# A change to a kernel

A Trainium2 kernel in raw Bass. Each change is traced through the code before it is run; then its result is given, and at the end why.

## The inputs

From the reference program:

~~~python
D_MODEL = 1024
BATCH = 1
SEQ = 512
DEPTH = 2
N_EVEN = (DEPTH + 1) // 2
N_ODD = DEPTH // 2
D_FF = 256 * ((8 * D_MODEL // 3 + 255) // 256)
NORM_EPS = 1e-6
SC_WIDTH = D_MODEL // 2
SC_KERNEL = 3
ATT_HEAD_DIM = 64
ATT_HEADS = D_MODEL // 128
ATT_WIDTH = ATT_HEADS * ATT_HEAD_DIM
IDX_HEADS = D_MODEL // 128
IDX_DIM = ATT_HEAD_DIM
TOPK_MAX = 256
Q_BLOCK = 128
EV_MIX_WIDTH = SC_WIDTH + ATT_WIDTH
EV_PROJ = 3 * SC_WIDTH + 3 * ATT_WIDTH + IDX_HEADS * IDX_DIM + IDX_DIM + IDX_HEADS
DN_HEAD_DIM = 128
DN_HEADS = D_MODEL // 128
DN_WIDTH = DN_HEADS * DN_HEAD_DIM
DN_KERNEL = 4
CHUNK = 64
OD_PROJ = 4 * DN_WIDTH + 2 * DN_HEADS
ROPE_THETA = 500000.0
ROPE_DIM = ATT_HEAD_DIM // 4
kernel_name = "hybrid_conv_dsa_gdn_macaron"
_drawn_inputs = setup_inputs
def setup_inputs(seed: int = 0) -> dict:
    key = jax.random.key(seed)
    ks = jax.random.split(key, 16)
    f32 = jnp.float32
    def nrm(k, shape, fan_in):
        return jax.random.normal(k, shape, f32) * fan_in ** -0.5
    x = jax.random.normal(ks[0], (BATCH, SEQ, D_MODEL), f32)
    positions = jnp.broadcast_to(jnp.arange(SEQ, dtype=jnp.int32), (BATCH, SEQ))
    norm_gain = 1.0 + 0.02 * jax.random.normal(ks[1], (DEPTH, 3, D_MODEL), f32)
    ffn_w_gate = nrm(ks[2], (DEPTH, 2, D_MODEL, D_FF), D_MODEL)
    ffn_w_up = nrm(ks[3], (DEPTH, 2, D_MODEL, D_FF), D_MODEL)
    ffn_w_down = nrm(ks[4], (DEPTH, 2, D_FF, D_MODEL), D_FF)
    ev_w_in = nrm(ks[5], (N_EVEN, D_MODEL, EV_PROJ), D_MODEL)
    ev_conv_w = nrm(ks[6], (N_EVEN, SC_KERNEL, SC_WIDTH), SC_KERNEL)
    ev_w_out = nrm(ks[7], (N_EVEN, EV_MIX_WIDTH, D_MODEL), EV_MIX_WIDTH)
    od_w_in = nrm(ks[8], (N_ODD, D_MODEL, OD_PROJ), D_MODEL)
    od_conv_w = nrm(ks[9], (N_ODD, DN_KERNEL, 3 * DN_WIDTH), DN_KERNEL)
    od_a_log = jnp.log(jax.random.uniform(ks[10], (N_ODD, DN_HEADS), f32, 1.0, 16.0))
    dt = jnp.exp(jax.random.uniform(ks[11], (N_ODD, DN_HEADS), f32, math.log(1e-3), math.log(1e-1)))
    od_dt_bias = dt + jnp.log(-jnp.expm1(-dt))
    od_o_gain = 1.0 + 0.02 * jax.random.normal(ks[12], (N_ODD, DN_HEAD_DIM), f32)
    od_w_out = nrm(ks[13], (N_ODD, DN_WIDTH, D_MODEL), DN_WIDTH)
    final_gain = 1.0 + 0.02 * jax.random.normal(ks[14], (D_MODEL,), f32)
    return {"x": x, "positions": positions, "norm_gain": norm_gain,
            "ffn_w_gate": ffn_w_gate, "ffn_w_up": ffn_w_up, "ffn_w_down": ffn_w_down,
            "ev_w_in": ev_w_in, "ev_conv_w": ev_conv_w, "ev_w_out": ev_w_out,
            "od_w_in": od_w_in, "od_conv_w": od_conv_w, "od_a_log": od_a_log,
            "od_dt_bias": od_dt_bias, "od_o_gain": od_o_gain, "od_w_out": od_w_out,
            "final_gain": final_gain}
def setup_inputs(seed=0):
    import zlib
    import numpy as np
    out = dict(_drawn_inputs(seed))
    spreads = {}
    factors = {}
    for name, (base, spread) in spreads.items():
        noise = np.random.default_rng([zlib.crc32(name.encode()), seed]).standard_normal(out[name].shape)
        drawn = base * np.exp(spread * noise) if base else spread * noise
        out[name] = __import__('jax').numpy.asarray(drawn.astype(out[name].dtype))
    for name, factor in factors.items():
        out[name] = (out[name] * factor).astype(out[name].dtype)
    return out
~~~

## The kernel

This version passes the check below. Parts that the changes do not touch are left out, as marked.

~~~python
from contextlib import ExitStack
import numpy as np
import concourse.bass as bass
from concourse import mybir
F32 = mybir.dt.float32
F32R = mybir.dt.float32r
I32 = mybir.dt.int32
ALU = mybir.AluOpType
ACT = mybir.ActivationFunctionType
P = 128
D = 1024
T = 512
KT = D // P
TT = T // P
# ... lines 15 to 19 left out
HEADS = 8
HD = 64
TOPK = T // 4
ROUNDS = TOPK // 8
LEVELS = 7
NEG = -3.0e38
MARK = -3.3e38
# ... lines 27 to 33 stand in the diff
EVO_N, EVO_S = EV_N + len(EV_UNITS), EV_S + len(EV_UNITS)
F1_N, F1_S = EVO_N + KT, EVO_S + KT
F2_N, F2_S = F1_N + FFN_UNITS, F1_S + FFN_STEPS
OD_N, OD_S = F2_N + FFN_UNITS, F2_S + FFN_STEPS
ODO_N, ODO_S = OD_N + len(OD_UNITS), OD_S + len(OD_UNITS)
# ... lines 39 to 44 left out
GU2 = GU1 + 2 * FT
OD0 = GU2 + 2 * FT
ODO0 = OD0 + len(OD_UNITS)
# ... lines 48 to 54 stand in the diff
            return HALF * P
    return KT * P
def ev_extras():
# ... lines 58 to 71 left out
ATT_STEPS = {"logits": 0, "scale": 2, "turn": 4, "values": 6}
def attention_slots():
    slots = len(EV_UNITS) * KT - ATT_SLOT - max(ATT_STEPS.values())
    out = {}
    for q in range(Q_ITEMS):
        for step, at in ATT_STEPS.items():
            out.setdefault(ATT_SLOT + q * slots // Q_ITEMS + at, []).append((step, q))
# ... lines 79 to 92 stand in the diff
    for g in range(HEADS):
        for behind, chain in ((2, CHAIN2), (1, CHAIN1)):
            for name, at in chain.items():
# ... lines 96 to 100 left out
LN_EXP, SILU = "natural_log_exp_and_others", "silu_and_others"
ACCS = KT - 1
HALF0 = KT * P // 2
# ... lines 104 to 111 stand in the diff
    return (0, 2, 3, 5)[f]
def half_blocks(m, level, odd):
    s = 2 ** (level - 1)
# ... lines 115 to 117 left out
def pi_parts(value, count, bits=7):
    parts = []
    for _ in range(count):
        scale = 2.0 ** (np.floor(np.log2(value)) - bits + 1)
        parts.append(float(np.floor(value / scale) * scale))
        value -= parts[-1]
    return parts
def program(nc, A, out):
    with ExitStack() as ctx:
        def sem(name):
            return ctx.enter_context(nc.semaphore(name))
        def sb(name, shape, dt=F32):
            return nc.alloc_sbuf_tensor(name, [P] + shape, dt)
        x = sb("x", [KT, T])
        h_at = (nc.sbuf_base + 31) // 32 * 32
        h_hi, h_lo = sb("h_hi", [KT, T], F32R), sb("h_lo", [KT, T], F32R)
        y_feat = nc.alloc_sbuf_tensor_at("y_feat", [P, KT, T], F32, offset=h_at)
        y_out = nc.alloc_sbuf_tensor_at("y_out", [P, KT, T], F32, offset=h_at + KT * T * 4)
        raw = sb("raw", [4, HALF * P])
        w_hi, w_lo = sb("w_hi", [2, HALF * P], F32R), sb("w_lo", [2, HALF * P], F32R)
        consts = sb("consts", [len(CONSTS), P])
# ... lines 139 to 141 left out
        silu_g = sb("silu_g", [2, T])
        act_f = sb("act_f", [2, T])
        sq = sb("sq", [2, T])
# ... lines 145 to 147 left out
        const = {name: consts[:, i, :] for i, name in enumerate(CONSTS)}
        region = nc.sbuf_base
        region0 = (region + 31) // 32 * 32
# ... lines 151 to 161 left out
        a_hi, a_lo = ffn("a_hi", [FT, T], F32R), ffn("a_lo", [FT, T], F32R)
        ev = Plan()
        emix_hi, emix_lo = ev("emix_hi", [KT, T], F32R), ev("emix_lo", [KT, T], F32R)
        iq, qT, kT = ev("iq", [4, T]), ev("qT", [4, T]), ev("kT", [4, T])
        ik = ev("ik", [T])
        vtok = ev("vtok", [TT, 4, P])
        y_f = iq
        cosT, sinT = ev("cosT", [T]), ev("sinT", [T])
        roped_in = hf
        cbuf, ubuf = ev("cbuf", [T]), ev("ubuf", [T])
        score = ev("score", [TT - 1, T])
        relu_s = ev("relu_s", [2, T])
        probs = silu_g
# ... lines 175 to 180 left out
        od = Plan()
        omix_hi, omix_lo = od("omix_hi", [KT, T], F32R), od("omix_lo", [KT, T], F32R)
        o_n = nc.alloc_sbuf_tensor_at("o_n", [P, KT, T], F32, offset=region0 + KT * T * 4)
        qc, kc, vc = (od(n, [2, T]) for n in ("qc", "kc", "vc"))
        kn = od("kn", [TT, P])
        g_b = kn
        e_row = od("e_row", [TT, P])
        dec_t, dec_a = od("dec_t", [TT, P]), od("dec_a", [TT, P])
# ... lines 189 to 199 stand in the diff
        g_tok, g_cum = od("g_tok", [TT, HEADS]), od("g_cum", [TT, HEADS])
        beta, beg = od("beta", [TT, HEADS]), od("beg", [TT, HEADS])
        ba_tok = od("ba_tok", [TT, 2 * HEADS])
        gt1, gt2 = od("gt1", [TT, HEADS]), od("gt2", [TT, HEADS])
        alog, dtb = od("alog", [HEADS]), od("dtb", [HEADS])
        od_conv = od("od_conv", [3 * HEADS, 4])
# ... lines 206 to 211 stand in the diff
        x_in = [sem(f"x_in{k}") for k in range(KT)]
        half_in, half_hi, half_lo = sem("half_in"), sem("half_hi"), sem("half_lo")
        raw_in = [sem(f"raw_in{i}") for i in range(4)]
        hi_ready, lo_ready, unit_done, evac = sem("hi_ready"), sem("lo_ready"), sem("unit_done"), sem("evac")
        sq_ready, acc_done, sum_done, rstd_ready = sem("sq_ready"), sem("acc_done"), sem("sum_done"), sem("rstd_ready")
        hhi_ready, h_ready, y_made = sem("hhi_ready"), sem("h_ready"), sem("y_made")
        gate_scaled, silu_done, a_scaled = sem("gate_scaled"), sem("silu_done"), sem("a_scaled")
        ahi_ready, a_ready = sem("ahi_ready"), sem("a_ready")
        act_seq, dve_seq = sem("act_seq"), sem("dve_seq")
        ev_in, conv_in, od_in = sem("ev_in"), sem("conv_in"), sem("od_in")
        ang_ready, trig_ready = sem("ang_ready"), sem("trig_ready")
        rot_done, cos_part, roped = sem("rot_done"), sem("cos_part"), sem("roped")
        idx_mm, relu_done, idx_added = sem("idx_mm"), sem("relu_done"), sem("idx_added")
        y_conv, emhi, emix_ready = sem("y_conv"), sem("emhi"), sem("emix_ready")
        logit_mm, masked, exp_done = sem("logit_mm"), sem("masked"), sem("exp_done")
        arcp_ready, probs_ready = sem("arcp_ready"), sem("probs_ready")
        turned, probsT_ready, pv_done, y_taken = sem("turned"), sem("probsT_ready"), sem("pv_done"), sem("y_taken")
        conv_done, act_done, state_mm = sem("conv_done"), sem("act_done"), sem("state_mm")
        ba_turned, ba_tok_in, gate_exp = sem("ba_turned"), sem("ba_tok_in"), sem("gate_exp")
        g_ready, gcum_mm, g_cum_in = sem("g_ready"), sem("gcum_mm"), sem("g_cum_in")
# ... lines 232 to 238 stand in the diff
        o_sq, o_sum, o_rstd, on_ready = (sem(n) for n in ("o_sq", "o_sum", "o_rstd", "on_ready"))
        gated, ohi, omix_ready = sem("gated"), sem("ohi"), sem("omix_ready")
        qdec_ready, e_row_ready = sem("qdec_ready"), sem("e_row_ready")
        stored, y_scaled_v, y_scaled_p = sem("stored"), sem("y_scaled_v"), sem("y_scaled_p")
        block = ctx.enter_context(nc.Block())
# ... lines 244 to 246 left out
        @block.sync
        def _(sp):
            def load(n, src, i=0):
                if n >= 4:
                    sp.wait_ge(lo_ready, n - 3 + 4 * i)
                sp.dma_start(raw[:, n % 4, 0:unit_width(n)], src).then_inc(raw_in[n % 4], 16)
            def ffn_loads(f, first=0):
# ... lines 254 to 256 left out
                with sp.Fori(1, 2 * FT // 4) as i:
                    for u in range(4):
                        row = i * 4 + (row0 + u)
                        sp.wait_ge(lo_ready, i * 4 + (n0 + u - 3))
                        sp.dma_start(raw[:, (n0 + u) % 4, 0:KT * P],
                                     A["w8"][bass.ds(row, 1)].rearrange("a p c -> (a p) c")).then_inc(raw_in[(n0 + u) % 4], 16)
                with sp.Fori(0, 2 * KT // 4) as i:
                    for u in range(4):
                        n = n0 + 2 * FT + u
                        row = i * 4 + (f * 2 * KT + u)
                        sp.wait_ge(lo_ready, i * 4 + (n - 3))
                        sp.dma_start(raw[:, n % 4, :],
                                     A["wd"][bass.ds(row, 1)].rearrange("a p c -> (a p) c")).then_inc(raw_in[n % 4], 16)
            sp.dma_start(x[:, 0, :], A["x"][:, 0, :]).then_inc(x_in[0], 16)
            sp.dma_start(raw[:, 0, 0:HALF0], A["w8"][GU_ROW[0]][:, 0:HALF0]).then_inc(half_in, 16)
            sp.dma_start(x[:, 1, :], A["x"][:, 1, :]).then_inc(x_in[1], 16)
            sp.dma_start(raw[:, 0, HALF0:KT * P], A["w8"][GU_ROW[0]][:, HALF0:KT * P]).then_inc(raw_in[0], 16)
            for k in range(2, KT):
                sp.dma_start(x[:, k, :], A["x"][:, k, :]).then_inc(x_in[k], 16)
            load(1, A["w8"][GU_ROW[0] + 1])
            sp.dma_start(consts[:], A["consts"]).then_inc(consts_in, 16)
            load(2, A["w8"][GU_ROW[0] + 2])
            load(3, A["w8"][GU_ROW[0] + 3])
            sp.dma_start(freq[:], A["freq"]).then_inc(ev_in, 16)
            sp.dma_start(hf[:, 1, :].bitcast(I32), A["pos"].broadcast_to([P, T])).then_inc(ev_in, 16)
# ... lines 282 to 284 left out
            sp.wait_ge(evac, FFN_STEPS)
            sp.dma_start(ev_conv[:], A["ev_conv"]).then_inc(conv_in, 16)
# ... lines 287 to 292 left out
            sp.wait_ge(evac, OD_S)
            sp.dma_start(alog[:], A["alog"].broadcast_to([P, HEADS])).then_inc(od_in, 16)
            sp.dma_start(dtb[:], A["dtb"].broadcast_to([P, HEADS])).then_inc(od_in, 16)
            sp.dma_start(od_conv[:], A["od_conv"]).then_inc(od_in, 16)
# ... lines 297 to 302 stand in the diff
                sp.dma_start(out[m * P:(m + 1) * P, :], y_out[:, m, :]).then_inc(stored, 16)
            sp.wait_ge(stored, 16 * KT)
        @block.tensor
        def _(pe):
            def unit(n, bank, k0, acts, first, last, i=0, between=None, wait_k=None):
                pe.wait_ge(lo_ready, n + 1 + 4 * i)
                tiles_n = unit_width(n) // P
                for k in range(tiles_n):
# ... lines 311 to 317 left out
                    ins = pe.matmul(bank, wl, hi, start=False, stop=last and k == tiles_n - 1)
                    if k == tiles_n - 1:
                        ins.then_inc(unit_done, 1)
# ... lines 321 to 331 left out
            def square_sum(r):
# ... lines 333 to 335 left out
                pe.matmul(misc[:, 0, :], const["ones"], sq_acc[:], start=True, stop=True).then_inc(sum_done, 1)
            def first_unit(r, n, bank):
# ... lines 338 to 345 left out
                for k in range(KT):
                    pe.wait_ge(h_ready, 8 * r + k + 1)
                    ins = pe.matmul(bank, w_hi[:, n % 2, k * P:(k + 1) * P], h_lo[:, k, :], start=False,
                                    stop=k == KT - 1)
                ins.then_inc(unit_done, 1)
# ... lines 351 to 395 left out
            def ev_side_pe(u):
                kind, m = EV_UNITS[u]
                if kind == "ik":
# ... lines 399 to 402 left out
                    for t in range(TT):
                        ins = pe.matmul(misc[:, 2, t * HEADS:(t + 1) * HEADS], roped_in[:, 0, t * P:(t + 1) * P],
                                        const["ident"][:, HD:HD + HEADS], start=True, stop=True)
                    ins.then_inc(rot_done, 1)
# ... lines 407 to 411 left out
                elif kind == "v":
                    pe.wait_ge(evac, EV_S + u + 1)
                    pe.wait_ge(roped, u)
                    for t in range(TT):
                        ins = pe.transpose(misc[:, 0, t * P:(t + 1) * P], roped_in[:, u % 2, t * P:(t + 1) * P],
                                           const["ident"])
                    ins.then_inc(rot_done, 1)
# ... lines 419 to 429 left out
            def att_turn(q):
# ... lines 431 to 434 left out
                for c in range(b + 1):
                    ins = pe.transpose(misc[:, 2, c * P:(c + 1) * P], probs[:, q % 2, c * P:(c + 1) * P], const["ident"])
                ins.then_inc(turned, 1)
            def att_pv(q):
# ... lines 439 to 442 left out
                for c in range(b + 1):
                    ins = pe.matmul(misc[r, 3, 0:P], vtok[:, c, h // 2, r.start:r.stop], probsT[:, q % 2, c, :],
                                    start=c == 0, stop=c == b)
                ins.then_inc(pv_done, 1)
# ... lines 447 to 472 left out
            def prep_pe(j):
                if j == 2:
                    pe.wait_ge(evac, OD_S + 1)
                    pe.wait_ge(rstd_ready, 5)
                    for t in range(TT):
                        ins = pe.matmul(misc[:, 0, t * 16:(t + 1) * 16], hf[:, 0, t * P:(t + 1) * P],
                                        const["ident"][:, 0:16], start=True, stop=True)
                    ins.then_inc(ba_turned, 1)
                if j == 12:
                    pe.wait_ge(g_ready, 1)
                    pe.matmul(misc[:, 1, 0:TT * HEADS], const["tri"], g_tok[:].rearrange("p t h -> p (t h)"),
                              start=True, stop=True).then_inc(gcum_mm, 1)
            def each(dst, lhs, rhs, cut=lambda m: m):
                for t in range(TT):
                    ins = pe.matmul(cut(dst[:, t, :]), lhs[:, t, :], cut(rhs[:, t, :]), start=True, stop=True)
                return ins
# ... lines 489 to 546 stand in the diff
                    if g >= 1:
                        pe.wait_ge(o_rstd, g)
                    each(X[1], k_beg[:, i], u_inv[:, i]).then_inc(w_mm, 1)
                elif name[:3] == "new":
# ... lines 551 to 555 left out
                    ins = pe.matmul(X[1][:, t, :], u_inv[:, i, t, :], v_beta[:, i, t, :], start=True, stop=t == 0)
                    if t:
                        ins = pe.matmul(X[1][:, t, :], neg_w[:, t, :], state[:, t % 2, :], start=False, stop=True)
                    ins.then_inc(vnew_mm, 1)
                elif name[:3] == "out":
                    t = int(name[3:])
                    pe.wait_ge(vnew_ready, TT * g + t + 1)
                    if t == 0:
                        pe.wait_ge(qdec_ready, g + 1)
# ... lines 565 to 569 left out
                    if t:
                        pe.matmul(X[0][:, t, :], state[:, t % 2, :], q_dec[:, i, t, :], start=True, stop=False)
                    pe.matmul(X[0][:, t, :], v_new[:, t % 2, :], intra_t[:, i, t, :], start=t == 0, stop=True)\
                        .then_inc(out_mm, 1)
                elif name == "osum":
                    pe.wait_ge(o_sq, g + 1)
                    pe.matmul(prod[:, 3, :], const["ones"], sq_acc[:], start=True, stop=True).then_inc(o_sum, 1)
# ... lines 577 to 596 left out
            pe.matmul(misc[:, 0, :], const["ones"], sq[:, 1, :], start=False, stop=True).then_inc(sum_done, 1)
        @block.scalar
        def _(act):
            seq = [0]
            def link(ins):
                seq[0] += 1
                ins.then_inc(act_seq, 1)
                act.wait_ge(act_seq, seq[0])
# ... lines 605 to 622 left out
            def square(r, m):
                if m >= 2:
                    act.wait_ge(acc_done, ACCS * r + max(m - 2, 1))
                act.activation(sq[:, m % 2, :], x[:, m, :], ACT.Square).then_inc(sq_ready, 1)
# ... lines 627 to 630 left out
            def ffn_act(f):
                n0, s0 = FFN_AT[f]
                def pair(i, tail=False, peeled=False):
                    for u in range(4):
# ... lines 635 to 647 left out
                        else:
                            act.wait_ge(gate_scaled, FT * f + u // 2 + 1 + 2 * sem_i)
                            act.activation(silu_g[:, s % 2, :], silu_g[:, s % 2, :], ACT.Silu).then_inc(silu_done, 1)
# ... lines 651 to 737 left out
            def prep_act(j):
                if j == 4:
                    act.wait_ge(ba_tok_in, 1)
                    act.activation(beta[:], ba_tok[:, :, 0:HEADS], ACT.Exp, scale=-1.0).then_inc(gate_exp, 1)
# ... lines 742 to 745 left out
                if j == 14:
                    act.wait_ge(g_cum_in, 1)
                    act.activation(beg[:], g_cum[:], ACT.Exp).then_inc(gate_exp, 1)
# ... lines 749 to 762 stand in the diff
                elif name == "decay":
# ... lines 764 to 769 stand in the diff
                    act.activation(dec_t[:], dec_t[:], ACT.Exp)
# ... lines 771 to 777 stand in the diff
                    act.activation(neg_w[:], X[1], ACT.Copy, scale=-1.0).then_inc(w_ready, 1)
                elif name == "osquare":
                    act.wait_ge(out_mm, TT * (g + 1))
                    act.activation(sq_acc[:], prod[:, 1, :], ACT.Square).then_inc(o_sq, 1)
# ... lines 782 to 785 left out
            for u in range(1, len(OD_UNITS) + 1):
                kind, h = OD_UNITS[u - 1]
                for k in range(KT):
# ... lines 789 to 793 left out
                        split(OD_N + u + 1)
                    if k == 2 and kind == "z":
                        act.wait_ge(evac, OD_S + u)
# ... lines 797 to 802 stand in the diff
                        act.wait_ge(conv_done, u - 1)
                        act.activation(dst, dst, ACT.Silu).then_inc(act_done, 1)
            for m in range(KT):
# ... lines 806 to 809 left out
        @block.vector
        def _(dve):
            seq = [0]
            def link(ins):
                seq[0] += 1
                ins.then_inc(dve_seq, 1)
                dve.wait_ge(dve_seq, seq[0])
            def split(n, i=0):
# ... lines 818 to 821 left out
                dve.tensor_tensor(w_lo[:, n % 2, 0:w], raw[:, n % 4, 0:w], w_hi[:, n % 2, 0:w].bitcast(F32),
                                  ALU.subtract).then_inc(lo_ready, 1)
            def lo(r, m):
                dve.wait_ge(hhi_ready, 8 * r + m + 1)
                dve.scalar_tensor_tensor(h_lo[:, m, :], x[:, m, :], gains[:, r, m:m + 1], h_hi[:, m, :].bitcast(F32),
                                         ALU.mult, ALU.subtract).then_inc(h_ready, 1)
# ... lines 828 to 900 left out
            for k in range(2):
                a = slice(k * HALF0, (k + 1) * HALF0)
                dve.wait_ge((half_hi, hi_ready)[k], 1)
                ins = dve.tensor_tensor(w_lo[:, 0, a], raw[:, 0, a], w_hi[:, 0, a].bitcast(F32), ALU.subtract)
                ins.then_inc((half_lo, lo_ready)[k], 1)
# ... lines 906 to 909 left out
            def ev_extra_dve(items):
                for kind, b, j in items:
                    w = (b + 1) * P
                    if kind == "idx":
# ... lines 914 to 916 left out
                        if j == 0:
                            ins = dve.tensor_scalar(score[:, b - 1, 0:w], relu_s[:, q % 2, 0:w], wcol, None, ALU.mult)
                        else:
                            ins = dve.scalar_tensor_tensor(score[:, b - 1, 0:w], relu_s[:, q % 2, 0:w], wcol,
                                                           score[:, b - 1, 0:w], ALU.mult, ALU.add)
                        ins.then_inc(idx_added, 1)
                        dve.wait_ge(idx_added, q + 1)
                        if j == HEADS - 1:
                            link(dve.tensor_tensor(score[:, b - 1, b * P:w], score[:, b - 1, b * P:w], const["neg_future"],
                                                   ALU.add))
# ... lines 927 to 951 left out
            def att_dve(step, q):
                if step == "logits":
# ... lines 954 to 958 left out
                    mask = score[:, b - 1, 0:w] if b else const["neg_future"]
# ... lines 960 to 1031 left out
            def prep_dve(j):
# ... lines 1033 to 1049 left out
                if j == 14:
# ... lines 1051 to 1054 left out
                    link(dve.tensor_tensor(beg[:], beg[:], beta[:], ALU.mult))
            M = [tiles(misc[:, i, :]) for i in range(4)]
            def col(t, g):
                return t[:, :, g:g + 1].broadcast_to([P, TT, P])
            def same(m):
                return m.unsqueeze(1).broadcast_to([P, TT, P])
            X = [tiles(prod[:, i, :]) for i in (1, 3)]
            def stage_dve(g, name):
                i = g % 2
                if name == "spread":
                    if g == 0:
                        dve.wait_ge(g_ready, 1)
                    dve.tensor_copy(g_b[:], col(g_tok, g)).then_inc(gb_ready, 1)
                elif name == "decay":
                    dve.wait_ge(grow_mm, g + 1)
                    dve.wait_ge(e_row_ready, g + 1)
                    link(dve.tensor_tensor(dec_a[:], M[0], col(g_cum, g), ALU.subtract))
# ... lines 1072 to 1109 stand in the diff
                    t = int(name[3:])
                    dve.wait_ge(vnew_mm, TT * g + t + 1)
                    dve.tensor_copy(v_new[:, t % 2, :], X[1][:, t, :]).then_inc(vnew_ready, 1)
# ... lines 1113 to 1125 left out
            def od_finish(u, k):
                kind, h = OD_UNITS[u]
                bank = prod[:, 2 * ((OD_S + u) % 2), :]
                if k == 0:
# ... lines 1130 to 1133 left out
                    dst = {"ba": hf[:, 0, :], "z": hf[:, h % 2, :]}.get(kind, pre)
# ... lines 1135 to 1146 left out
                elif kind in "qkv" and k in TAP_SLOTS:
# ... lines 1148 to 1154 left out
                    ins = dve.scalar_tensor_tensor(dst[:, j:T], pre[:, 0:T - j], od_conv[:, c, 3 - j:4 - j],
                                                   dst[:, j:T], ALU.mult, ALU.add)
                    if j < 3:
                        link(ins)
                    else:
                        ins.then_inc(conv_done, 1)
                        dve.wait_ge(conv_done, u)
            for u in range(1, len(OD_UNITS) + 1):
# ... lines 1163 to 1175 left out
            for m in V_STORES:
                dve.tensor_tensor(y_out[:, m, :], y_feat[:, m, :], rstd[:], ALU.mult).then_inc(y_scaled_v, 1)
        @block.gpsimd
# ... lines 1179 to 1184 stand in the diff
                    a = sq[:, 0, :] if m == 1 else sq_acc[:]
                    if m == 1 and r:
                        pool.wait_ge(sum_done, r)
                    pool.tensor_tensor(sq_acc[:], a, sq[:, m % 2, :], ALU.add).then_inc(acc_done, 1)
# ... lines 1189 to 1198 left out
            for n in range(EV_N + POOL_UNIT, EVO_N + 2):
                pool.wait_ge(hi_ready, n + 1)
                pool.tensor_tensor(w_lo[:, n % 2, 0:KT * P], raw[:, n % 4, 0:KT * P], w_hi[:, n % 2, 0:KT * P].bitcast(F32),
                                   ALU.subtract).then_inc(lo_ready, 1)
            for r in (2, 3, 4):
                add_squares(r)
            for g in range(HEADS):
                pool.wait_ge(dec_exp, g + 1)
# ... lines 1207 to 1225 stand in the diff
            pool.wait_ge(y_made, KT)
            for m in P_STORES:
                pool.tensor_tensor(y_out[:, m, :], y_feat[:, m, :], rstd[:], ALU.mult).then_inc(y_scaled_p, 1)
def shape_constants():
    i, j = np.indices((P, P))
    rot = np.zeros((P, P), np.float32)
    half = HD // 8
    for m in range(P):
        if m % HD < half:
            rot[m + half, m] = -1.0
# ... lines 1236 to 1246 stand in the diff
def rope_frequencies():
    f = np.float32(500000.0) ** (-np.arange(0, HD // 4, 2, dtype=np.float32) / np.float32(HD // 4))
    row = np.arange(P) % HD
# ... lines 1250 to 1301 left out
~~~

## The check

Each version is built for the chip and then run in the instruction-level simulator with its race detector on. The run must end, and the outputs must be finite and agree with the reference within bounds. A version can fail by a data race, a semaphore race, a deadlock, NaN or inf, wrong values, a read of memory that it has not written, or a refusal by the build. The simulator fills memory that was never written with NaN and refuses most reads of bytes that still belong to an earlier tile.

## Change 1, to the kernel above

~~~diff
--- before.py
+++ after.py
@@ -27,7 +27,7 @@
 SPLIT = -3.15e38
 EV_UNITS = [("ik", 0)] + [("iq", m) for m in range(4)] + [("k", m) for m in range(4)] + [("q", m) for m in range(4)] \
     + [("v", m) for m in range(4)] + [(w, m) for m in range(4) for w in "cxb"]
-OD_UNITS = [("ba", 0)] + [(w, h) for h in range(HEADS) for w in "qkv"] + [("z", h) for h in range(HEADS)]
+OD_UNITS = [("ba", 0)] + [(w, h) for h in range(HEADS) for w in "kqv"] + [("z", h) for h in range(HEADS)]
 ROPED = ("iq", "k", "q")
 FFN_UNITS, FFN_STEPS = 2 * FT + 2 * KT, FT + KT
 EV_N, EV_S = FFN_UNITS, FFN_STEPS
@@ -48,7 +48,11 @@
 GU3 = ODO0 + KT
 GU_ROW = [GU0, GU1, GU2, GU3]
 ROWS8 = GU3 + 2 * FT
-CONSTS = ["ident", "ones", "tri", "neg_future", "rot", "dup", "dup_rot"] + [f"level{l}" for l in range(1, LEVELS + 1)]
+BLK = 16
+BLOCKS = P // BLK
+LOW = 4
+UPPER = range(LOW + 1, LEVELS + 1)
+CONSTS = ["ident", "ones", "tri", "neg_future", "rot", "dup", "dup_rot", "block", "block_eye"] + [f"level{l}" for l in UPPER]
 def unit_width(n):
     for n0, _ in FFN_AT:
         if n0 + 2 * FT <= n < n0 + FFN_UNITS:
@@ -79,14 +83,14 @@
     for steps in out.values():
         steps.sort(key=lambda e: e[1])
     return out
-CHAIN1 = {"spread": -17, "decay": -13, "mask": -11, "squareq": -12, "normq": -9, "scaleq": -6,
-          "squarek": -4, "normk": -3, "scalek": 0, "gram": 4, "turn1": 7}
-CHAIN1.update({"y2": 11, "t2": 13, "y3": 15, "t3": 17, "y4": 18, "t4": 20, "y5": 21, "t5": 22, "y6": 24, "t6": 25,
-               "y7": 26, "t7": 27})
+CHAIN1 = {"spread": -17, "decay": -13, "mask": -11, "squarek": -12, "normk": -9, "scalek": -6, "kk": -4,
+          "squareq": -4, "normq": -1, "scaleq": 2, "gram": 5, "turn": 12,
+          "y5": 14, "t5": 16, "y6": 18, "t6": 20, "y7": 22, "t7": 24}
 CHAIN2 = {"w": 9, "new0": 11, "out0": 13, "new1": 15, "out1": 17, "new2": 19, "out2": 21, "new3": 23, "out3": 25,
           "osquare": 26, "osum": 29, "fin": 33}
 TAP_SLOTS = (2, 3, 4, 6)
 FIRST = 4
+BLK_TILE = 3
 def delta_slots():
     per = 3 * KT
     out = {}
@@ -104,8 +108,9 @@
 P_STORES = (2, 5)
 V_STORES = tuple(m for m in range(KT) if m not in P_STORES)
 STORES = [(0, "v", 1), (1, "v", 2), (2, "p", 1), (3, "v", 3), (4, "v", 4), (6, "v", 5), (5, "p", 2), (7, "v", 6)]
-TU = 2 * LEVELS - 1
-TM = 2 * (LEVELS - 1) - 1
+UP = LEVELS - LOW
+TU = 2 * UP
+TM = 2 * UP - 1
 N_SIDE = 17
 Q_ITEMS = TT * HEADS
 def norm_of(f):
@@ -189,11 +194,13 @@
         a_mat = od("a_mat", [TT, P])
         b_lvl = od("b_lvl", [2, TT, P])
         t_inv = od("t_inv", [TT, P])
+        rows, rows_tmp = od("rows", [TT, BLK]), od("rows_tmp", [TT, BLK])
         y_lvl = od("y_lvl", [TT, P])
         u_inv, intra_t = (od(n, [2, TT, P]) for n in ("u_inv", "intra_t"))
         e_last = od("e_last", [2, TT, 1])
         v_beta, k_beg, k_dec = (od(n, [2, TT, P]) for n in ("v_beta", "k_beg", "k_dec"))
         q_dec = nc.alloc_sbuf_tensor_at("q_dec", [P, 2, TT, P], F32, offset=region0 + 5 * T * 4)
+        blk = nc.alloc_sbuf_tensor_at("blk", [P, TT, BLK, BLK], F32, offset=region0 + BLK_TILE * T * 4)
         neg_w = nc.alloc_sbuf_tensor_at("neg_w", [P, TT, P], F32, offset=region0 + 7 * T * 4)
         pre = hf[:, 1, :]
         state, v_new = od("state", [2, P]), od("v_new", [2, P])
@@ -206,6 +213,7 @@
         o_gain = od("o_gain", [1])
         prod = nc.alloc_psum_tensor("prod", [P, 4, T], F32)
         misc = nc.alloc_psum_tensor("misc", [P, 4, T], F32)
+        blocks = nc.dram_tensor("blocks", (HEADS, BLOCKS, TT, BLK, BLK), F32).ap()
         def tiles(ap):
             return ap.rearrange("p (t c) -> p t c", t=TT)
         gains_in, consts_in = sem("gains_in"), sem("consts_in")
@@ -232,7 +240,9 @@
         qk_sq, qk_sum, qk_rstd, qk_ready = sem("qk_sq"), sem("qk_sum"), sem("qk_rstd"), sem("qk_ready")
         gb_ready, grow_mm, dif_ready, dec_exp = sem("gb_ready"), sem("grow_mm"), sem("dif_ready"), sem("dec_exp")
         dec_ready, kk_mm, gram_mm, a_made = sem("dec_ready"), sem("kk_mm"), sem("gram_mm"), sem("a_made")
-        b_made, b1_turned, tu_ready = sem("b_made"), sem("b1_turned"), sem("tu_ready")
+        gram_used, blk_out, blk_in = sem("gram_used"), sem("blk_out"), sem("blk_in")
+        rows_seq, t_made = sem("rows_seq"), sem("t_made")
+        b_made, t_turned, tu_ready = sem("b_made"), sem("t_turned"), sem("tu_ready")
         y_mm, y_ready, t_mm = sem("y_mm"), sem("y_ready"), sem("t_mm")
         w_mm, w_ready = sem("w_mm"), sem("w_ready")
         vnew_mm, vnew_ready, out_mm, state_ready = sem("vnew_mm"), sem("vnew_ready"), sem("out_mm"), sem("state_ready")
@@ -297,6 +307,19 @@
             sp.dma_start(o_gain[:], A["o_gain"]).then_inc(od_in, 16)
             for u in range(4, len(OD_UNITS) + KT):
                 load(OD_N + u, A["w8"][OD0 + u])
+                g = u // 3 - 3
+                if u % 3 == 0 and 0 <= g < HEADS:
+                    sp.wait_ge(a_made, g + 1)
+                    for b in range(BLOCKS):
+                        p = slice(b * BLK, (b + 1) * BLK)
+                        sp.dma_start(blocks[g, b].rearrange("t k j -> k t j"), a_mat[p, :, p]).then_inc(blk_out, 16)
+                    sp.wait_ge(blk_out, 16 * BLOCKS * (g + 1))
+                    if g:
+                        sp.wait_ge(t_made, g)
+                    for b in range(BLOCKS):
+                        sp.dma_start(blk[b * BLK:(b + 1) * BLK].rearrange("p t k j -> p (t k j)"),
+                                     blocks[g, b:b + 1].rearrange("a t k j -> a (t k j)")
+                                     .broadcast_to([BLK, TT * BLK * BLK])).then_inc(blk_in, 16)
             ffn_loads(3)
             for m, scaled, count in STORES:
                 sp.wait_ge({"v": y_scaled_v, "p": y_scaled_p}[scaled], count)
@@ -489,58 +512,55 @@
             M = [tiles(misc[:, i, :]) for i in range(4)]
             X = [tiles(prod[:, i, :]) for i in (1, 3)]
             def stage_pe(g, name):
-                L = g * (LEVELS - 1)
                 i = g % 2
                 if name == "decay":
                     if g >= 1:
-                        pe.wait_ge(tu_ready, TU * (g - 1) + 2)
+                        pe.wait_ge(qk_rstd, 2 * g)
                     pe.wait_ge(gb_ready, g + 1)
                     for t in range(TT):
                         ins = pe.matmul(M[0][:, t, :], g_b[:, t, :], const["tri"], start=True, stop=True)
                     ins.then_inc(grow_mm, 1)
                 elif name in ("normq", "normk"):
-                    j = "qk".index(name[-1])
+                    j = "kq".index(name[-1])
                     pe.wait_ge(qk_sq, 2 * g + j + 1)
                     if j == 0:
                         pe.wait_ge(dif_ready, g + 1)
                     else:
-                        pe.wait_ge(qk_rstd, 2 * g + 1)
+                        pe.wait_ge(a_made, g + 1)
                     pe.matmul(misc[:, 0, :], const["ones"], sq[:, j, :], start=True, stop=True).then_inc(qk_sum, 1)
+                elif name == "kk":
+                    pe.wait_ge(qk_ready, 2 * g + 1)
+                    each(M[0], kn, kn).then_inc(kk_mm, 1)
                 elif name == "gram":
                     pe.wait_ge(qk_ready, 2 * g + 2)
                     pe.wait_ge(act_done, 3 * g + 3)
                     if g >= 1:
                         pe.wait_ge(tu_ready, TU * g)
-                    each(M[0], kn, kn).then_inc(kk_mm, 1)
                     each(M[1], kn, tiles(qc[:, g % 2, :]))
                     for t in range(TT):
                         pe.transpose(M[2][:, t, :], kn[:, t, :], const["ident"])
                     for t in range(TT):
                         ins = pe.transpose(M[3][:, t, :], vc[:, g % 2, t * P:(t + 1) * P], const["ident"])
                     ins.then_inc(gram_mm, 1)
-                elif name == "turn1":
-                    pe.wait_ge(b_made, LEVELS * g + 1)
-                    pe.wait_ge(a_made, 5 * g + 1)
+                elif name == "turn":
+                    pe.wait_ge(t_made, g + 1)
+                    pe.wait_ge(gram_used, 4 * (g + 1))
                     for t in range(TT):
-                        ins = pe.transpose(M[0][:, t, :], b_lvl[:, 1, t, :], const["ident"])
-                    ins.then_inc(b1_turned, 1)
+                        ins = pe.transpose(M[1][:, t, :], t_inv[:, t, :], const["ident"])
+                    ins.then_inc(t_turned, 1)
                 elif name[0] == "y":
-                    l = int(name[1:])
-                    pe.wait_ge(b_made, LEVELS * g + l)
-                    pe.wait_ge(tu_ready, TU * g + 2 * (l - 1) - (l > 2))
-                    if l == 2:
-                        pe.wait_ge(a_made, 5 * g + 2)
+                    l = int(name[1:]) - LOW
+                    pe.wait_ge(b_made, UP * g + max(l, 2))
+                    pe.wait_ge(tu_ready, TU * g + max(2 * (l - 1), 1))
                     each(M[3], b_lvl[:, l % 2], u_inv[:, i]).then_inc(y_mm, 1)
-                    if l > 2:
+                    if l > 1:
                         for t in range(TT):
                             ins = pe.transpose(M[1][:, t, :], u_inv[:, i, t, :], const["ident"])
                         ins.then_inc(t_mm, 1)
                 elif name[0] == "t":
                     l = int(name[1:])
-                    pe.wait_ge(y_ready, L + l - 1)
-                    if l == 2:
-                        pe.wait_ge(a_made, 5 * (g + 1))
-                    pe.wait_ge(tu_ready, TU * g + 2 * (l - 1))
+                    pe.wait_ge(y_ready, UP * g + l - LOW)
+                    pe.wait_ge(tu_ready, TU * g + 2 * (l - LOW) - 1)
                     each(M[2], t_inv, y_lvl, lambda m: half_blocks(m, l, 1)).then_inc(t_mm, 1)
                 elif name == "w":
                     pe.wait_ge(tu_ready, TU * (g + 1))
@@ -749,14 +769,13 @@
             M = [tiles(misc[:, i, :]) for i in range(4)]
             X = [tiles(prod[:, i, :]) for i in (1, 3)]
             def stage_act(g, name):
-                L = g * (LEVELS - 1)
                 i = g % 2
                 if name in ("squareq", "squarek"):
-                    j = "qk".index(name[-1])
+                    j = "kq".index(name[-1])
                     act.wait_ge(act_done, 3 * g + j + 1)
-                    act.activation(sq[:, j, :], (qc, kc)[j][:, i, :], ACT.Square).then_inc(qk_sq, 1)
+                    act.activation(sq[:, j, :], (kc, qc)[j][:, i, :], ACT.Square).then_inc(qk_sq, 1)
                 elif name in ("normq", "normk"):
-                    j = "qk".index(name[-1])
+                    j = "kq".index(name[-1])
                     act.wait_ge(qk_sum, 2 * g + j + 1)
                     link(act.activation(silu_g[:, j, :], misc[:, 0, :], ACT.Ln, bias=eps[:]))
                     act.activation(silu_g[:, j, :], silu_g[:, j, :], ACT.Exp, scale=-0.5).then_inc(qk_rstd, 1)
@@ -764,6 +783,7 @@
                     act.wait_ge(grow_mm, g + 1)
                     if g >= 1:
                         act.wait_ge(qdec_ready, g)
+                        act.wait_ge(gram_used, 4 * g)
                     act.activation(e_row[:], M[0], ACT.Exp).then_inc(e_row_ready, 1)
                 elif name == "mask":
                     act.wait_ge(dif_ready, g + 1)
@@ -771,7 +791,7 @@
                     act.activation(dec_a[:], dec_a[:], ACT.Exp, scale=-1.0).then_inc(dec_exp, 1)
                 elif name[0] == "y":
                     l = int(name[1:])
-                    act.wait_ge(y_mm, L + l - 1)
+                    act.wait_ge(y_mm, UP * g + l - LOW)
                     act.activation(y_lvl[:], M[3], ACT.Copy).then_inc(y_ready, 1)
                 elif name == "w":
                     act.wait_ge(w_mm, g + 1)
@@ -797,6 +817,8 @@
                         act.activation(hf[:, h % 2, :], hf[:, h % 2, :], ACT.Silu).then_inc(act_done, 1)
                     if k == 5 and kind == "z":
                         act.wait_ge(gated, h + 1)
+                        if h == BLK_TILE:
+                            act.wait_ge(t_made, HEADS)
                         act.activation(omix_hi[:, h, :], act_f[:, 0, :], ACT.Copy).then_inc(ohi, 1)
                     if k == 7 and kind in "qkv":
                         dst = {"q": qc, "k": kc, "v": vc}[kind][:, h % 2, :]
@@ -1072,38 +1094,39 @@
                     link(dve.tensor_scalar(dec_t[:], dec_a[:], 0.0, None, ALU.min))
                     dve.tensor_scalar(dec_a[:], dec_a[:], 0.0, None, ALU.max).then_inc(dif_ready, 1)
                 elif name == "scaleq":
-                    dve.wait_ge(qk_rstd, 2 * g + 1)
-                    dve.scalar_tensor_tensor(qc[:, i, :], qc[:, i, :], float(P ** -0.5), silu_g[:, 0, :],
+                    dve.wait_ge(qk_rstd, 2 * g + 2)
+                    dve.scalar_tensor_tensor(qc[:, i, :], qc[:, i, :], float(P ** -0.5), silu_g[:, 1, :],
                                              ALU.mult, ALU.mult).then_inc(qk_ready, 1)
                 elif name == "scalek":
-                    dve.wait_ge(qk_rstd, 2 * g + 2)
-                    dve.tensor_tensor(kn[:].rearrange("p t c -> p (t c)"), kc[:, i, :], silu_g[:, 1, :], ALU.mult)\
+                    dve.wait_ge(qk_rstd, 2 * g + 1)
+                    dve.tensor_tensor(kn[:].rearrange("p t c -> p (t c)"), kc[:, i, :], silu_g[:, 0, :], ALU.mult)\
                         .then_inc(qk_ready, 1)
+                elif name == "kk":
+                    dve.wait_ge(kk_mm, g + 1)
+                    dve.wait_ge(dec_ready, 2 * g + 1)
+                    if g:
+                        dve.wait_ge(b_made, UP * g)
+                    dve.tensor_tensor(a_mat[:], M[0], dec_a[:], ALU.mult).then_inc(a_made, 1)
                 elif name == "gram":
                     dve.tensor_copy(e_last[:, i], e_row[:, :, P - 1:P])
-                    dve.wait_ge(kk_mm, g + 1)
-                    dve.wait_ge(dec_ready, 2 * g + 1)
-                    dve.tensor_tensor(a_mat[:], M[0], dec_a[:], ALU.mult).then_inc(a_made, 1)
                     dve.wait_ge(gram_mm, g + 1)
-                    dve.tensor_tensor(v_beta[:, i], M[3], col(beta, g), ALU.mult).then_inc(a_made, 1)
-                elif name == "turn1":
-                    dve.wait_ge(b_made, LEVELS * g + 1)
-                    dve.tensor_tensor(t_inv[:], same(const["ident"]), b_lvl[:, 1], ALU.subtract).then_inc(tu_ready, 1)
-                    dve.wait_ge(b1_turned, g + 1)
-                    dve.tensor_tensor(u_inv[:, i], same(const["ident"]), M[0], ALU.subtract).then_inc(tu_ready, 1)
-                    dve.tensor_tensor(k_beg[:, i], M[2], col(beg, g), ALU.mult).then_inc(a_made, 1)
+                    dve.tensor_tensor(v_beta[:, i], M[3], col(beta, g), ALU.mult).then_inc(gram_used, 1)
+                    dve.tensor_tensor(k_beg[:, i], M[2], col(beg, g), ALU.mult).then_inc(gram_used, 1)
                     dve.wait_ge(dec_ready, 2 * g + 2)
-                    dve.tensor_tensor(intra_t[:, i], M[1], dec_t[:], ALU.mult).then_inc(a_made, 1)
+                    dve.tensor_tensor(intra_t[:, i], M[1], dec_t[:], ALU.mult).then_inc(gram_used, 1)
                     dve.tensor_tensor(k_dec[:, i], M[2], dec_t[:, :, P - 1:P].broadcast_to([P, TT, P]), ALU.mult)\
-                        .then_inc(a_made, 1)
+                        .then_inc(gram_used, 1)
+                elif name == "turn":
+                    dve.wait_ge(t_turned, g + 1)
+                    dve.tensor_copy(u_inv[:, i], M[1]).then_inc(tu_ready, 1)
                 elif name[0] == "t":
                     l = int(name[1:])
-                    dve.wait_ge(t_mm, TM * g + 2 * l - 3)
+                    dve.wait_ge(t_mm, TM * g + 2 * (l - LOW) - 1)
                     u, du = (half_blocks(m, l, 1) for m in (u_inv[:, i], M[2]))
                     dve.tensor_tensor(u, u, du, ALU.subtract).then_inc(tu_ready, 1)
-                elif name[0] == "y" and name != "y2":
+                elif name[0] == "y" and name != f"y{LOW + 1}":
                     l = int(name[1:])
-                    dve.wait_ge(t_mm, TM * g + 2 * l - 4)
+                    dve.wait_ge(t_mm, TM * g + 2 * (l - LOW) - 2)
                     tm, tt = (half_blocks(m, l - 1, 0) for m in (t_inv[:], M[1]))
                     dve.tensor_copy(tm, tt).then_inc(tu_ready, 1)
                 elif name[:3] == "new":
@@ -1179,6 +1202,8 @@
         def _(pool):
             def same(m):
                 return m.unsqueeze(1).broadcast_to([P, TT, P])
+            def mask(l):
+                pool.tensor_tensor(b_lvl[:, (l - LOW) % 2], a_mat[:], same(const[f"level{l}"]), ALU.mult).then_inc(b_made, 1)
             def add_squares(r):
                 for m in range(1, KT - (r == 6)):
                     pool.wait_ge(sq_ready, 8 * r + m + 1)
@@ -1207,19 +1232,36 @@
                 pool.tensor_tensor(dec_a[:], dec_a[:], beta[:, :, g:g + 1].broadcast_to([P, TT, P]), ALU.mult)\
                     .then_inc(dec_ready, 1)
                 pool.tensor_tensor(dec_t[:], dec_t[:], same(const["tri"]), ALU.mult).then_inc(dec_ready, 1)
+                pool.wait_ge(a_made, g + 1)
+                if g:
+                    pool.wait_ge(y_mm, UP * g)
+                for l in (LOW + 2, LOW + 1):
+                    mask(l)
+                pool.tensor_copy(rows[:], const["block_eye"][:, 0:BLK].unsqueeze(1).broadcast_to([P, TT, BLK]))\
+                    .then_inc(rows_seq, 1)
                 pool.wait_ge(qk_ready, 2 * g + 2)
-                for l in range(1, LEVELS + 1):
-                    if l == 1:
-                        pool.wait_ge(a_made, 5 * g + 1)
-                    if l >= 3:
-                        if l == 3:
-                            pool.wait_ge(tu_ready, TU * g + 2)
-                        else:
-                            pool.wait_ge(y_mm, (LEVELS - 1) * g + l - 3)
-                    pool.tensor_tensor(b_lvl[:, l % 2], a_mat[:], same(const[f"level{l}"]), ALU.mult).then_inc(b_made, 1)
-                    if l == 2:
-                        pool.tensor_tensor(q_dec[:, g % 2].rearrange("p t c -> p (t c)"), qc[:, g % 2, :],
-                                           e_row[:].rearrange("p t c -> p (t c)"), ALU.mult).then_inc(qdec_ready, 1)
+                pool.tensor_tensor(q_dec[:, g % 2].rearrange("p t c -> p (t c)"), qc[:, g % 2, :],
+                                   e_row[:].rearrange("p t c -> p (t c)"), ALU.mult).then_inc(qdec_ready, 1)
+                pool.wait_ge(blk_in, 16 * BLOCKS * (g + 1))
+                seq = (2 * BLK - 1) * g + 1
+                for k in range(BLK - 1, 0, -1):
+                    pool.wait_ge(rows_seq, seq)
+                    pool.tensor_tensor(rows_tmp[:, :, 0:k], blk[:, :, k, 0:k],
+                                       rows[:, :, k:k + 1].broadcast_to([P, TT, k]), ALU.mult).then_inc(rows_seq, 1)
+                    pool.wait_ge(rows_seq, seq + 1)
+                    pool.tensor_tensor(rows[:, :, 0:k], rows[:, :, 0:k], rows_tmp[:, :, 0:k], ALU.subtract)\
+                        .then_inc(rows_seq, 1)
+                    seq += 2
+                pool.wait_ge(rows_seq, seq)
+                if g:
+                    pool.wait_ge(tu_ready, TU * g)
+                pool.tensor_tensor(t_inv[:].rearrange("p t (b j) -> p t b j", j=BLK),
+                                   rows[:].unsqueeze(2).broadcast_to([P, TT, BLOCKS, BLK]),
+                                   same(const["block"]).rearrange("p t (b j) -> p t b j", j=BLK), ALU.mult)\
+                    .then_inc(t_made, 1)
+                pool.wait_ge(t_made, g + 1)
+                pool.wait_ge(y_mm, UP * g + 1)
+                mask(LEVELS)
             for r in (5, 6):
                 add_squares(r)
             pool.wait_ge(rstd_ready, 7)
@@ -1236,11 +1278,12 @@
         elif m % HD < 2 * half:
             rot[m - half, m] = 1.0
     c = {
+        "block": i // BLK == j // BLK, "block_eye": i % BLK == j,
         "ident": i == j, "ones": np.ones((P, P)), "tri": i <= j, "neg_future": np.where(j > i, NEG, 0.0),
         "rot": rot, "dup": (i == j % HD) & (i < HD),
         "dup_rot": np.where(i < HD, np.tile(rot[:, :HD], (1, 2)), 0.0),
     }
-    for l in range(1, LEVELS + 1):
+    for l in UPPER:
         s = 2 ** (l - 1)
         c[f"level{l}"] = (i // (2 * s) == j // (2 * s)) & (i // s % 2 == 1) & (j // s % 2 == 0)
     return np.ascontiguousarray(np.stack([np.asarray(c[n], np.float32) for n in CONSTS], axis=1))
~~~

### Trace

1. Hunks in order.
- `OD_UNITS` goes from "qkv" to "kqv".
- `CONSTS` drops seven level masks and adds "block", "block_eye" and three levels, so 14 rows become 12.
- `CHAIN1` is rescheduled. `kk` becomes its own stage at -4, `gram` moves from 4 to 5, and levels 1 to 4 go.
- `TU`=6 and `TM`=5 with `UP`=3.
- New buffers are `rows`, `rows_tmp`, `blk` (aliasing tiles 3 and 4 of the `omix_hi` region) and DRAM `blocks`.
- Semaphores `gram_used`, `blk_out`, `blk_in`, `rows_seq`, `t_made`, `t_turned` are added and `b1_turned` is dropped.
- SP gains the block round trip. The PE, ACT and DVE stages are renumbered.
- Pool gains `mask`, the row elimination and a moved `q_dec`. The host constants follow.

2. Space and aliases. `consts` shrinks by 2 x 512 = 1024 bytes, and `rows` plus `rows_tmp` add 512. `blk` is 4*16*16*4 = 4096 bytes, two tiles of 2048 at tile 3. `q_dec` starts at tile 5, so they do not meet. `omix_hi[:, 3]` is written only after `act.wait_ge(t_made, HEADS)`, and tile 4 follows on the same ACT queue. That alias is closed.

3. SP round trip. `g = u // 3 - 3` gives u=9→0, 18→3, 30→7, and u=33 is excluded. Each trip adds 128 to `blk_out` and waits for 128*(g+1) before reading `blocks` back, so the whole sum is awaited and no partial count can satisfy it. `blk` is rewritten after `t_made, g`. Does `a_mat` get overwritten while the DMA reads it? DVE `kk` waits `b_made, UP * g`; the third mask of the previous head follows `t_made`, which follows `blk_in`, which follows `blk_out`. It is ordered. For a deadlock, SP at u=9 needs `a_made` 1, which comes from an early unit while units through 9 are already loaded. No cycle shows in the printed lines.

4. Row elimination. Per head `rows_seq` gets 1 + 15*2 = 31 increments, and `seq = 31*g + 1`. At k=15 the wait is 31g+1 (the copy); at k=8 it is 31g+15; after k=1 it is 31g+31. Every Pool read of Pool-written bytes has a wait. The recurrence x_j -= x_k L[k,j] for k from 15 down solves x(I+L)=e_i, and only j<k is used, so the unmasked upper part of `a_mat` is harmless. The `t_inv` write has at most three free dims per operand, which fits the 3-D patterns the Trainium skill's VectorE scalar-operand page names for tensor-tensor. Its earlier readers are covered by `tu_ready, TU * g`.

5. Level counts. `tu_ready` per head: turn 1, t5 2, y6 3, t6 4, y7 5, t7 6 = `TU`. PE y5/y6/y7 wait 1, 2, 4; t5/t6/t7 wait 1, 3, 5. `t_mm`: t5 1, y6 2, t6 3, y7 4, t7 5 = `TM`; DVE waits 1, 2, 3, 4, 5. `b_lvl` slots are l=6→0, 5→1, 7→1, and mask 7 waits `y_mm, UP * g + 1`. All of these agree.

6. PSUM bank 0. The sequence is decay, normk, kk, normq. normk waits `dif_ready`, kk waits `qk_ready` 2g+1 (after the Ln read), normq waits `a_made` g+1, and the next decay waits `qk_rstd` 2g. Banks 1 to 3 are protected by `gram_used` 4(g+1) before turn and by `tu_ready` TU*g before gram. Clean.

7. Two-deep buffers across heads. `CHAIN2` runs one period (24 slots) behind `CHAIN1`, from `((2, CHAIN2), (1, CHAIN1))`. So `out3` of head g-2, at 25, falls at slot 1 of head g. It reads `q_dec[:, i, 3, :]` with the same parity as head g. Similarly `intra_t`, `k_beg`, `v_beta` and `k_dec` are rewritten by DVE only after `gram_mm` of head g, at slot 5. PE matmuls complete in program order, so `out3` is done by then. Those buffers are safe.

8. What orders Pool's write of `q_dec[:, g % 2]` after that `out3`? Before the change Pool had waited `a_made, 5 * g + 1`, which followed `kk_mm` issued in gram at slot 4, after `out3`. Now `a_made, g + 1` comes from `kk` at slot -4. The waits between `a_made` and the write are these:
- `y_mm, UP * g`: y7 of head g-1, at 22-24 = -2.
- `qk_ready, 2 * g + 2`: scaleq at slot 2, from `qk_rstd` 2g+2, from normq on PE at slot -1.

Every PE event reached so far precedes slot 1.

9. Does DVE carry a later PE event into scaleq? DVE before slot 2 runs `new3` of g-2 (slot -1, `vnew_mm`) and t7 of g-1 (slot 0, `t_mm`). Both PE producers precede `out3`. ACT's wait on `out_mm, TT * (g + 1)` sits in `osquare` at slot 2, after its normq work at -1. `blk_in` and `t_made` come later on Pool than `q_dec`. The DVE body of `out` is among left-out lines; `out3` is the last chunk, and a state hand-off there is not shown. The unit alignment of the slots is left out as well.

10. By hand for g=2: PE issues new3(0), normq(2), t7(1), out3(0). Once t7(1) completes, DVE may do t7 and scaleq(2), and Pool may write `q_dec[:, 0]`. Meanwhile PE `out3` of head 0 may still be reading `q_dec[:, 0, 3, :]`. The same holds for g=3 through 7. For g=0 and 1 no earlier reader exists. `out2`, at 21-24 = -3, precedes normq and is safe, so only the t=3 tile is exposed.

11. Remaining places. `e_row` is rewritten after `qdec_ready, g` and `gram_used, 4 * g`. `kn` is kept from scalek (-6) through gram (5), and the next spread is at 7 on DVE after `gram_mm`. `silu_g` and `sq` are chained through `qk_sum` and `a_made`. Host rows for the reordered units lie in left-out lines.

12. Weighing. Arithmetic, counts and the new DMA path hold. The moved `kk` took away the edge that kept Pool's `q_dec` write behind `out3` of two heads earlier, and no printed wait replaces it. In time PE will often be early, but a detector that asks for an order should report the pair. The forecast is a data race on `q_dec`; the doubt lies in the left-out `out` lines.

Verdict before the run: it fails with a data race (chance of passing: 24 in 100).

### Result

The version failed with a data race.

~~~text
RaceCondition: Single-core race (core 0)
WRITE(q_dec_96) without proper synchronization with prior op READ(q_dec_96) which is PE instruction #6304, but this WRITE is only synchronized with PE instructions through #6300.
Prior Instruction I-5295 :  PE Matmult wait:S[vnew_ready]>=4 out=[dt.float32@prod_set+896:[[2048, 128], [1, 128]]] in=[dt.float32@q_dec_96_set+384:[[1024, 128], [1, 128]], dt.float32@state_99_set+128:[[256, 128], [1, 128]]] start_tensor_calc=True stop_tensor_calc=False tile_size=(128, 128) tile_position=(0, 0) 
Current Instruction I-12249 :  PL TensorTensor wait:S[qk_ready]>=6 out=[dt.float32@q_dec_96_set:[[1024, 128], [1, 512]]] in=[dt.float32@qc_77_set:[[1024, 128], [1, 512]], dt.float32@e_row_81_set:[[512, 128], [1, 512]]] op=AluOpType.mult  update:S[qdec_ready]++1
~~~

## Trying a fix

Step 10 found this. I-5295, waiting `vnew_ready` 4 and reading `q_dec` at +384, is head 0's `out3`; I-12249, waiting `qk_ready` 6, is head 2's Pool write. Its PE knowledge ends at #6300, short of #6304. Pool needs `out_mm` at `TT * (g - 1)`.

~~~diff
--- before.py
+++ after.py
@@ -1241,4 +1241,6 @@
                     .then_inc(rows_seq, 1)
                 pool.wait_ge(qk_ready, 2 * g + 2)
+                if g >= 2:
+                    pool.wait_ge(out_mm, TT * (g - 1))
                 pool.tensor_tensor(q_dec[:, g % 2].rearrange("p t c -> p (t c)"), qc[:, g % 2, :],
                                    e_row[:].rearrange("p t c -> p (t c)"), ALU.mult).then_inc(qdec_ready, 1)
~~~

`out_mm` gains TT per head, so `TT * (g - 1)` covers all reads of head g-2, and PE increments it in order. In the printed code `out3` of head g-2 needs nothing that Pool makes after this wait, so no cycle appears. The other two-deep buffers wait for `gram_mm`, after `out3`. What remains is a second fault hidden in left-out lines, perhaps around `qc` or the reordered units. Chance of passing: 82 in 100.

The patched version passed the check.

The run confirms that the `out_mm` wait closes the reported race and exposes no other; the patched version was not run on a chip. It cures the fault and keeps the whole change: it orders Pool's write behind `out3` of head g-2. The forecast's "The other two-deep buffers wait for `gram_mm`" is too wide: `e_last[:, i]` is copied before that wait.

## Why change 1 failed

The deciding rule, from the Trainium skill's architecture page, is that engines are ordered only by semaphores. In the passing kernel `pool.wait_ge(a_made, 5 * g + 1)` followed `kk_mm`, which PE issued inside `gram` at slot 4, after `out3`; moving `kk` removed that edge. A chip could therefore be harmed by the missing order; whether timing ever makes the two overlap is not run.

The trace in hindsight. The forecast was right, and for the right cause. Steps 8 to 10 decided it, and they hold: the lost `a_made` edge, `out3` at slot 1 against `normq` at -1, and the hand run at g=2 naming the t=3 tile.

Step 4 leaned on a VectorE page for a Pool operand, so that legality was a guess; the patched version's pass settles it for the build and the simulator only. Steps 9 and 10 rested on the left-out `out` lines and unit alignment; the message settles that these hold no saving edge. Step 10's order of `new3` before `normq`, both at slot -1, is not printed either and does not bear on the race. The unseen host rows of step 11 are settled by the pass as well.

To carry over. When a stage that feeds another engine's wait is moved earlier in a software pipeline, recheck every buffer that engine overwrites after that wait: the wait may also have been the only thing placing the write behind an older iteration's reader.
